# A change to a kernel

A Trainium2 kernel in raw Bass. Each change is traced through the code before it is run; then its result is given, and at the end why.

## The inputs

From the reference program:

~~~python
D_MODEL = 1024
BATCH = 1
SEQ = 256
DEPTH = 1
CHUNK = 64
N_META = 16
SB_BLOCK = 128
HEAD_DIM = 64
SB_HEADS = D_MODEL // 128
RW_HEADS = D_MODEL // 128
C_SB = SB_HEADS * HEAD_DIM
C_RW = RW_HEADS * HEAD_DIM
W_LORA = 64
A_LORA = 64
V_LORA = 32
G_LORA = 160
RW_COLS = 3 * C_RW + W_LORA + A_LORA + G_LORA
IN_COLS = 3 * C_SB + RW_COLS + 2 * D_MODEL
FFN_HIDDEN = ((8 * D_MODEL // 3 + 255) // 256) * 256
RMS_EPS = 1e-6
GN_EPS = 64e-5
GDN_HEADS = 4
GDN_DK = 128
GDN_DV = 128
HG_HEADS = 4
HG_DK = 128
HG_DV = 128
GDN_QK = GDN_HEADS * GDN_DK
GDN_V = GDN_HEADS * GDN_DV
HG_K = HG_HEADS * HG_DK
HG_V = HG_HEADS * HG_DV
D_MIX = GDN_V + HG_V
D_IN = 2 * GDN_QK + 2 * GDN_V + 2 * GDN_HEADS + 2 * HG_K + 2 * HG_V
CONV_K = 4
N_EXPERTS = 64
N_GROUPS = 8
TOPK_GROUPS = 4
TOP_K = 8
D_EXPERT = 256
D_SHARED = 256
ROUTE_SCALE = 2.5
MOE_BLOCK = 128
EPS = 1e-6
_drawn_inputs = setup_inputs
def setup_inputs(seed=0):
    out = dict(first_inputs(seed))
    for name, value in second_inputs(seed + 1).items():
        if name != "x":
            out[name + "_2"] = value
    return out
def setup_inputs(seed=0):
    import zlib
    import numpy as np
    out = dict(_drawn_inputs(seed))
    spreads = {}
    factors = {'ln_x_b': 2.996,
     'norm1_w_2': 4.291,
     'gdn_norm_w_2': 24.953,
     'hg_lb_2': 6.467,
     'hg_norm_w_2': 20.785,
     'final_norm_w_2': 8.74,
     'w_up': 2.712,
     'a0': 3.073,
     'norm2_w_2': 8.0,
     'router_bias_2': 6.68}
    for name, (base, spread) in spreads.items():
        noise = np.random.default_rng([zlib.crc32(name.encode()), seed]).standard_normal(out[name].shape)
        drawn = base * np.exp(spread * noise) if base else spread * noise
        out[name] = __import__('jax').numpy.asarray(drawn.astype(out[name].dtype))
    for name, factor in factors.items():
        out[name] = (out[name] * factor).astype(out[name].dtype)
    return out
~~~

## The kernel

This version passes the check below. Parts that the changes do not touch are left out, as marked.

~~~python
import numpy as np
import concourse.bass as bass
from concourse import mybir
from contextlib import ExitStack, nullcontext
F32 = mybir.dt.float32
F32R = mybir.dt.float32r
ALU = mybir.AluOpType
ACT = mybir.ActivationFunctionType
AX = mybir.AxisListType
P = 128
D = 1024
KD = D // P
N_META, SEQ = 16, 256
# ... lines 14 to 23 left out
T2 = SEQ
GH = 4
# ... lines 26 to 36 left out
    def __init__(self, nc, ctx, name, after=None):
        self.name = name
        self.sem = ctx.enter_context(nc.semaphore(name)) if after is None else after.sem
        self.first = self.value = 0 if after is None else after.value
    def count(self, n):
        return self.first + n
    def on(self, instruction, by=1):
        instruction.then_inc(self.sem, by)
        self.value += by
        return self.value
class Memory:
    def __init__(self, tensor, at, end):
        self.tensor, self.at, self.end = tensor, at, end
    def take(self, *shape):
        n = int(np.prod(shape))
        view = self.view(self.at, *shape)
        self.at += n
        assert self.at <= self.end, (self.at, self.end)
        return view
# ... lines 56 to 77 left out
def build(nc, a, out):
    ctx = ExitStack()
    with ctx:
# ... lines 81 to 89 left out
        def place_at(name, shape, at, dt=F32R):
            assert at % 8 == 0 and at + int(np.prod(shape[1:])) <= total
            return nc.alloc_sbuf_tensor_at(name, shape, dt, offset=BASE + 4 * at)
        bank = [ctx.enter_context(nc.psum_tensor(f"bank{i}", [P, 512], F32)) for i in range(8)]
# ... lines 94 to 96 left out
        ones = mem.take(P)
# ... lines 98 to 109 left out
        eps_rms, eps_gn, one_col = mem.take(1), mem.take(1), mem.take(1)
# ... lines 111 to 115 left out
        mod = mem.take(6 * KD)
# ... lines 117 to 119 left out
        def param(name, i=0):
            if name in ROWS0:
                r = ROWS0[name][0] + i
                return vec0[:, r:r + 1]
            r = ROWS1[name][0] + i
            return vec1[:, r:r + 1]
        pe_s = Signal(nc, ctx, "tensor_done")
        act_s = Signal(nc, ctx, "scalar_done")
        dve_s = Signal(nc, ctx, "vector_done")
# ... lines 129 to 133 left out
        V, S, G, T = nc.vector, nc.scalar, nc.gpsimd, nc.tensor
        def columns(w, a0, a1):
            return [(w[:, a0:a1].rearrange("(k p) c -> p k c", p=P), 0, a1 - a0)]
        plan = []
        w_in, w_in2 = a["w_in"][0], a["w_in_2"][0]
        edges = [0, 512, 1024, 1536, 2048, 2560, 3072, 3360]
        for c0, c1 in zip(edges, edges[1:]):
            plan.append((KD, c1 - c0, columns(w_in, c0, c1)))
        gate_slot = {}
        for i, c0 in enumerate((3360, 3872, 4384, 4896)):
# ... lines 144 to 148 left out
        RW_OUT = len(plan)
# ... lines 150 to 159 left out
        for n in range(0, FT, 4):
            rows = min(4, FT - n)
# ... lines 162 to 168 stand in the diff
            plan.append((KD, 512, columns(a["w_out_2"][0], 512 * n, 512 * n + 512)))
        ready_at, counts = [], [0] * RING
        for n, (_, _, parts) in enumerate(plan):
            counts[n % RING] += 16 * len(parts)
            ready_at.append(counts[n % RING])
        slot_freed = {}
        issued = [0]
        def slot(n):
            rows, width, _ = plan[n]
            return ring[:, n % RING, 0:rows * width].rearrange("p (k c) -> p k c", k=rows)
        def load_slots(sp, upto):
# ... lines 180 to 187 left out
        def await_slot(pe, n):
            pe.wait_ge(slot_ready[n % RING].sem, ready_at[n])
        CUT = 3
# ... lines 191 to 196 left out
        def project(sources, n, tiles, evacuate, first_slot, n_slots, parts, owner=lambda m: ("act", "dve")[m % 2], banks=8,
# ... lines 198 to 214 left out
            def operands(part):
# ... lines 216 to 219 left out
                s, c0, w, _ = tiles[i]
                rows = plan[s][0]
                return slot(s)[:, :, c0:c0 + w], w_hi[i % CUT][:, 0:rows, 0:w], w_lo[i % CUT][:, 0:rows, 0:w]
            with nc.Block() if block is None else nullcontext(block) as block:
                @block.sync
                def _(sp):
                    load_slots(sp, first_slot + n_slots + RING)
                    if "sp" in between:
                        between["sp"](sp)
                @block.scalar
                def _(act):
                    def cut(part):
                        if part[0] == "w":
                            await_slot(act, tiles[part[1]][0])
# ... lines 234 to 271 left out
                    def _(pool):
                        between["pool"](pool)
# ... lines 274 to 348 left out
        def put_in(engine, m, psum):
# ... lines 350 to 354 left out
            dst = (kT[:, m - 4, 0:T1] if m < 8 else vT[:, m - 8, :] if m < 12
# ... lines 356 to 538 left out
        two = lambda b: b[:, :].rearrange("p (a b) -> p a b", b=T2)
        MODC, ROUND = 512, 32
# ... lines 541 to 551 left out
        def ada_load(sp, slots, n):
            i = (n % ROUND) % len(slots)
            if n % ROUND >= len(slots):
                sp.wait_ge(s_ada.sem, n - len(slots) + 1)
            cb, k = n // KD, n % KD
            ada_ready[i].on(sp.dma_start(slots[i], a["w_ada_2"][0][k * P:k * P + P, cb * MODC:cb * MODC + MODC]), 16)
# ... lines 558 to 564 left out
        def ada_copy(act, slots, r, rows):
            act.wait_ge(s_ada.sem, ROUND * (r + 1))
            s_ada_row.on(S.activation(slots[0], rows[:, :], ACT.Copy))
# ... lines 568 to 585 left out
        IN_ATTENTION, IN_FRONT = 3, 16
        for i in range(4):
            slot_freed[gate_slot[i]] = s_side, SIDE.index(("gate", 4 * i + 3)) + 1
        slot_freed[SB_OUT] = s_side, SIDE.index(("part", KD - 1)) + 1
# ... lines 590 to 595 left out
        def side_tile(pe, t):
            kind, m = SIDE[t]
            n, col, x = (gate_slot[m // 4], m % 4, xnT) if kind == "gate" else (SB_OUT, m, y_sb)
            await_slot(pe, n)
            if IN_ATTENTION <= t < IN_FRONT:
                before = [i for i in range(IN_ATTENTION, t) if side_at[i] == side_at[t]]
                if before:
                    pe.wait_ge(s_sidec.sem, copied(before[-1]))
# ... lines 604 to 617 left out
            def _(pool):
                pool_s.on(G.memset(v_tok[:, 2, :], 0.0))
            @block.tensor
            def _(pe):
                for i, n in enumerate(NT_TOK):
                    for j in range(CT):
                        t = T.transpose(bank[i][0:n, j * P:j * P + P], vT[:, j, i * P:i * P + n], ident)
                    pe_s.on(t)
            @block.vector
            def _(dve):
                dve.wait_ge(pool_s.sem, pool_s.value)
                for i, n in enumerate(NT_TOK):
                    dve.wait_ge(pe_s.sem, pe_s.value - 2 + i)
                    dve_s.on(V.tensor_copy(v_tok[0:n, i, :], bank[i][0:n, :]))
# ... lines 632 to 644 left out
            def _(sp):
                for n in range(ROUND):
                    ada_load(sp, ada_w, n)
# ... lines 648 to 759 left out
            def _(sp):
                load_slots(sp, gate_slot[3] + 1)
            @block.gpsimd
            def _(pool):
                for ap in (vS[:, :, 0:CH], vS[:, :, CH + T1:CH + T1P], Q2[:, :, NCH - 1, :, :], K2[:, :, NCH - 1, :, :]):
                    pool.wait_ge(pool_s.sem, pool_s.on(G.memset(ap, 0.0)))
# ... lines 766 to 780 left out
            def _(act):
                for t in range(IN_ATTENTION, IN_ATTENTION + 5):
                    side_copy(act, t)
                act.wait_ge(dve_s.sem, dve_s.value)
                act_s.on(S.activation(sh[0:64, 8, :], sh[0:64, 8, :], ACT.Tanh))
                n = act_s.on(S.activation(g_in, g_in, ACT.Sigmoid))
# ... lines 787 to 849 left out
            def _(act):
                act.wait_ge(dve_s.sem, dve_s.value)
                act.wait_ge(act_s.sem, act_s.on(S.activation(grow, grow, ACT.Ln)))
                act_s.on(S.activation(grow, grow, ACT.Exp, scale=-0.5))
# ... lines 854 to 872 left out
            def _(act):
                for t in range(IN_ATTENTION + 8, IN_FRONT):
                    side_copy(act, t)
# ... lines 876 to 894 left out
        with nc.Block() as block:
            dve0, pe0, act0 = dve_s.value, pe_s.value, act_s.value
            @block.tensor
            def _(pe):
# ... lines 899 to 908 left out
                for ch in range(NCH):
                    if ch >= 2:
                        pe.wait_ge(act_s.sem, act0 + 2 * (ch - 1))
# ... lines 912 to 935 left out
        with nc.Block() as block:
            dve0, pe0, act0 = dve_s.value, pe_s.value, act_s.value
            @block.gpsimd
            def _(pool):
                for n in range(6):
                    for half in HALF:
                        pool.wait_ge(pool_s.sem, pool_s.on(G.tensor_copy(low2[half, n, :], lower[n][half, half])))
# ... lines 943 to 951 left out
            def _(act):
                for g in range(NCH):
                    act.wait_ge(pe_s.sem, pe0 + g + 1)
                    act_s.on(S.activation(L[:, group(g), :], four(bank[g]), ACT.Copy))
            @block.vector
            def _(dve):
                dve.wait_ge(pool_s.sem, pool_s.value)
                for g in range(NCH):
                    dve.wait_ge(act_s.sem, act0 + g + 1)
# ... lines 961 to 972 left out
            def _(act):
                for g in range(NCH):
                    act.wait_ge(pe_s.sem, pe0 + NCH + g + 1)
                    act_s.on(S.activation(Xs[:, group(g), :], four(bank[g]), ACT.Copy))
# ... lines 977 to 1008 left out
                def products(b, left, right):
                    for q in range(CT):
                        for half in HALF:
                            mm = T.matmul(b[half, q * CH:q * CH + CH], left(half, q), right(half, q), start=True, stop=True)
                    return mm
# ... lines 1014 to 1193 left out
        AT_HID = AT_FMEM + 12 * T2
# ... lines 1195 to 1199 left out
        parts = (x_hi, x_lo, [place_at(f"merge_w_hi{i}", [P, KD, P], AT_HID + i * D) for i in range(CUT)],
                 [place_at(f"merge_w_lo{i}", [P, KD, P], AT_HID + (CUT + i) * D) for i in range(CUT)])
# ... lines 1202 to 1228 left out
        def cut_piece(act, r):
            n, src = piece(r)
            await_slot(act, n)
# ... lines 1232 to 1292 left out
        with nc.Block() as block:
# ... lines 1294 to 1352 left out
            def _(act):
                act.wait_ge(s_normed.sem, s_normed.value)
            merged0 = dve_s.value
            project([y_rw[:, :, N_META:T1], None], T2,
                    [(RW_OUT, m * P, P, 0) for m in range(KD)] + [(W_OUT + m // 4, (m % 4) * P, P, 1) for m in range(KD)],
                    merge, RW_OUT, 3, parts, owner=lambda m: "dve", rows_from=KD, block=block,
# ... lines 1359 to 1367 left out
        LOW = KD * T2 + 12 * (3 + T2) + 5 * GH * T2
# ... lines 1369 to 1371 left out
        xT = hT[:, :, N_META:T1]
        low = Memory(second_kept, 0, LOW)
        ht = low.take(KD, T2)
        raw2 = low.take(12, 3 + T2)
        proj_b = low.take(5, GH, T2)
        gate_a, f_b, i_b, q_b, gate_b = (proj_b[:, i] for i in range(5))
        o_all = view(LOW, KD, T2)
# ... lines 1379 to 1407 left out
        s_x2lo = Signal(nc, ctx, "second_x_lo_ready", after=s_ryc)
        s_bahi = Signal(nc, ctx, "beta_gate_weights_split", after=s_st)
        s_strsq = Signal(nc, ctx, "stream_out_squares", after=s_state)
        s_stracc = Signal(nc, ctx, "stream_out_squares_added", after=s_lm)
        s_strn = Signal(nc, ctx, "stream_out_norm", after=s_w)
# ... lines 1413 to 1415 left out
        block = ffn_stack.enter_context(nc.Block())
        @block.sync
        def _(sp):
            load_slots(sp, W_IN2 + RING)
# ... lines 1420 to 1509 left out
        def _(pool):
# ... lines 1511 to 1518 left out
            for j in range(1, KD):
                pool.wait_ge(s_strsq.sem, s_strsq.count(j + 1))
# ... lines 1521 to 1523 left out
        def second_gains_dve(dve):
            c0 = ROWS0["norm1_w_2"][0]
# ... lines 1526 to 1548 left out
        def second_norm_act(act):
# ... lines 1550 to 1558 left out
            s_root2.on(S.activation(rs_in, bank[0][:, 0:T2], ACT.Sqrt, bias=eps_in, scale=1.0 / D))
            for m in range(KD):
# ... lines 1561 to 1567 stand in the diff
        MIX2 = (total - AT_MIX2) // 8 * 8
        m2 = Memory(place_at("mixer2_memory", [P, MIX2], AT_MIX2, F32), 0, MIX2)
        qkv = m2.take(12, T2)
        gcB = m2.take(GH, T2)
        beB = m2.take(GH, T2)
# ... lines 1573 to 1575 left out
        ealog = m2.take(1)
        row_t = m2.take(T2)
# ... lines 1578 to 1584 stand in the diff
        s_silu2 = Signal(nc, ctx, "conv_silu")
        s_sqr = Signal(nc, ctx, "qk_squares")
        s_ssq = Signal(nc, ctx, "qk_square_sums")
        s_qln = Signal(nc, ctx, "qk_log_sums")
# ... lines 1589 to 1594 left out
        s_wide = Signal(nc, ctx, "rows_spread")
        s_widec = Signal(nc, ctx, "rows_spread_copied")
        s_cols = Signal(nc, ctx, "rows_turned")
# ... lines 1598 to 1605 stand in the diff
                for i in range(2):
# ... lines 1607 to 1610 left out
                s_ba.on(mm)
# ... lines 1612 to 1626 stand in the diff
                pe.wait_ge(s_qln.sem, 4)
                for i, rows in enumerate((rows_g, rows_b)):
                    for h in range(GH):
# ... lines 1630 to 1636 stand in the diff
                        t = T.transpose(bank[6][:, (2 * i + c) * GH:(2 * i + c) * GH + GH], rows[0:GH, c * P:c * P + P], ident[0:GH, 0:GH])
                s_cols.on(t)
        def front_act(act, m):
# ... lines 1640 to 1655 stand in the diff
                s_row_act.on(S.activation(rows_g[0:GH, :], rows_g[0:GH, :], ACT.Exp, scale=-1.0))
                act.wait_ge(s_row_act.sem, 3)
                s_row_act.on(S.activation(rows_g[0:GH, :], rows_g[0:GH, :], ACT.Ln, bias=one_col[0:GH, :]))
# ... lines 1659 to 1669 stand in the diff
                s_bound.on(S.activation(e_hg, e_hg, ACT.Exp))
                act.wait_ge(s_qln.sem, 4)
# ... lines 1672 to 1683 stand in the diff
                        if j == 3:
                            s_conv.on(V.tensor_scalar(qkv[:, c, :], raw2[:, c, 3:3 + T2], w, None, ALU.mult))
                        else:
# ... lines 1687 to 1713 stand in the diff
                s_bound.on(V.reciprocal(lb1, lb1))
                dve.wait_ge(s_bound.sem, s_bound.count(6))
# ... lines 1716 to 1727 stand in the diff
                dve.wait_ge(s_row_dve.sem, 1)
                s_row_dve.on(V.tensor_tensor(rows_g[0:GH, :], rows_g[0:GH, :], t, ALU.add))
                dve.wait_ge(s_row_dve.sem, 2)
# ... lines 1731 to 1752 stand in the diff
# ... lines 1753 to 1762 left out
        Xc, Tc, Lc, LMc = (small_of(LM2, 256 * i, B32) for i in range(4))
        WWc, W5, W6 = small_of(WW2, 0, B32), small_of(WW2, 256, B32), small_of(WW2, 512, 64)
# ... lines 1765 to 1774 left out
        with nc.Block() as block:
# ... lines 1776 to 1782 stand in the diff
# ... lines 1783 to 1792 left out
# ... lines 1793 to 1800 stand in the diff
                    for c in range(2):
                        dve_s.on(V.tensor_scalar(Dm[:, 2 * h + c, :], gcB[:, h, c * P:c * P + P], cols[:, c, h:h + 1], 0.0,
# ... lines 1803 to 1819 left out
            def _(dve):
                dve.wait_ge(act_s.sem, act0 + 1)
# ... lines 1822 to 1840 left out
            def _(pe):
                pe.wait_ge(dve_s.sem, marks["n2"])
                for q in range(2):
# ... lines 1844 to 1849 stand in the diff
# ... lines 1850 to 1855 left out
                dve.wait_ge(dve_s.sem, dve_s.on(V.tensor_tensor(Tc, Lc, wide(near_lower[:, 0, :], ALL, 2 * GH), ALU.mult)))
# ... lines 1857 to 1862 stand in the diff
                    act_s.on(S.activation(L2[:, 4 * q:4 * q + 4, :], pair(bank[q]), ACT.Copy))
            @block.gpsimd
            def _(pool):
                pool_s.on(G.memset(Tm2[0:64, :, 0:64], 0.0))
                pool.wait_ge(dve_s.sem, marks["cut"])
                pool.wait_ge(pe_s.sem, marks["turned"] + 1)
                pool_s.on(G.memset(X2, 0.0))
        s_lm2 = Signal(nc, ctx, "delta_level_blocks")
# ... lines 1871 to 1885 stand in the diff
                    n, g = todo2[i]
                    if i >= 2:
                        dve.wait_ge(s_w2.sem, i - 1)
                    s_lm2.on(V.tensor_tensor(LMc[:, part_of(g), :], Lc[:, part_of(g), :], wide(near_lower[:, n, :], ALL, 4), ALU.mult))
# ... lines 1890 to 1903 stand in the diff
                    s_grown.on(V.tensor_copy(Tm2[b, :, b], Tc[b]))
# ... lines 1905 to 1907 left out
            def _(pe):
                def products(to, left, right, g):
                    for q in range(4):
                        for b in B:
                            mm = T.matmul(to[b, q * B32:q * B32 + B32], left[b, 4 * g + q, :], right[b, 4 * g + q, :], start=True, stop=True)
                    return mm
                def block_product(i):
# ... lines 1915 to 1958 stand in the diff
                        act.wait_ge(s_xw2.sem, i - 1)
                    s_wc2.on(S.activation(WWc[:, part_of(g), :], compact(bank[g]), ACT.Copy))
# ... lines 1961 to 1964 left out
                for lo, hi in ((B[0], B[1]), (B[2], B[3])):
                    s_far2c.on(S.activation(X2[lo, :, hi], strip(bank[0], B32)[lo], ACT.Copy, scale=-1.0))
                act.wait_ge(s_far2.sem, s_far2.count(3))
# ... lines 1968 to 1973 stand in the diff
# ... lines 1974 to 1981 left out
        with nc.Block() as block:
            @block.sync
            def _(sp):
                for n in range(ROUND + 22, ROUND + 30):
                    ada_load(sp, ada_w2, n)
# ... lines 1987 to 2006 left out
            def _(pe):
                turn(pe, 0)
            @block.tensor
            def _(pe):
                pe.wait_ge(dve_s.sem, marks["rhs"])
                for h in range(GH):
                    mm = T.matmul(bank[0][:, h * P:h * P + P], X2[:, 2 * h, :], RR[:, h, :], start=True, stop=True)
                pe_s.on(mm)
# ... lines 2015 to 2032 left out
            def _(act):
                act.wait_ge(pe_s.sem, pe_s.value - 1)
                act_s.on(S.activation(S2, pair(bank[1]), ACT.Copy))
                s_gate_a.on(S.activation(q_sig, mats(q_b), ACT.Sigmoid))
                turned(act, 0)
# ... lines 2038 to 2046 left out
            def _(dve):
                dve.wait_ge(s_gate_a.sem, s_gate_a.count(2))
                for h in range(GH):
                    s_gate_d.on(V.tensor_scalar(f_b[:, h, :], f_b[:, h, :], lb1[:, h:h + 1], lb[:, h:h + 1], ALU.mult, ALU.add))
            @block.vector
            def _(dve):
                dve.wait_ge(pe_s.sem, pe_s.value)
                vt = vtok.rearrange("p (h c) t -> p h c t", c=2)
                dve.wait_ge(dve_s.sem, dve_s.on(V.tensor_tensor(RR, vt[:, :, 1, :], pair(bank[3]), ALU.subtract)))
# ... lines 2056 to 2080 left out
            def _(pe):
                pe.wait_ge(s_gate_a.sem, s_gate_a.count(4))
                turn(pe, 1)
            @block.vector
            def _(dve):
                for h in range(GH):
                    s_gate_d.on(V.tensor_scalar(kB[:, h, :], kB[:, h, :], lb1[:, h:h + 1], None, ALU.mult))
                dve.wait_ge(s_gate_a.sem, s_gate_a.count(3))
                s_gate_d.on(V.tensor_tensor(mats(q_b), mats(q_b), q_sig, ALU.mult))
# ... lines 2090 to 2099 left out
        def gated_norm(o, sq, norm, gate, gain, dst, per_head, beside={}):
            with nc.Block() as block:
                @block.vector
                def _(dve):
                    dve_s.on(V.tensor_tensor(sq, o, o, ALU.mult))
# ... lines 2105 to 2126 left out
                def _(dve):
# ... lines 2128 to 2131 left out
                    dve.wait_ge(dve_s.sem, dve_s.on(V.tensor_tensor(dst, dst, gate, ALU.mult)))
# ... lines 2133 to 2152 left out
        def rest_of_round(sp):
            for n in range(ROUND + 30, 2 * ROUND):
                ada_load(sp, ada_w2, n)
            sp.wait_ge(s_ada_turn.sem, 2)
# ... lines 2157 to 2168 stand in the diff
        s_qk = Signal(nc, ctx, "level_operands")
# ... lines 2170 to 2176 left out
        with nc.Block() as block:
            @block.sync
            def _(sp):
                for n in range(2 * ROUND + 6, 3 * ROUND):
                    ada_load(sp, ada_w2, n)
            @block.vector
            def _(dve):
# ... lines 2184 to 2234 left out
                c0 = ROWS0["norm2_w_2"][0]
# ... lines 2236 to 2238 left out
            def _(act):
# ... lines 2240 to 2252 left out
                act.wait_ge(s_a.sem, 4)
# ... lines 2254 to 2261 stand in the diff
            def _(pool):
                for r in range(1, 5):
# ... lines 2264 to 2268 left out
            def _(pe):
# ... lines 2270 to 2274 left out
                    s_a.on(mm)
# ... lines 2276 to 2281 stand in the diff
                for m in range(2 * GH):
# ... lines 2283 to 2296 left out
                for t in range(NEAR, 7):
# ... lines 2298 to 2300 left out
                    near_products(Kb[t % 2], Qb[t % 2], bank[2 + t % 2])
# ... lines 2302 to 2307 stand in the diff
                    T.matmul(bank[6 + h // 2][:, o + P:o + T2], itok[:, 2 * h, :], cross[:, h, :], start=True, stop=False)
# ... lines 2309 to 2312 left out
            def _(act):
                act.wait_ge(s_a.sem, 10)
                for q in range(2):
                    act_s.on(S.activation(oB[:, 2 * q:2 * q + 2, :], two(bank[6 + q]), ACT.Copy))
# ... lines 2317 to 2349 left out
        take = lambda name, shape, dt: ctx.enter_context(nc.sbuf_tensor(name, shape, dt))
# ... lines 2351 to 2496 left out
        with nc.Block() as block:
            @block.vector
            def _(dve):
                marks["late squares"] = dve_s.on(V.tensor_tensor(wsq, oB, oB, ALU.mult))
            @block.scalar
            def _(act):
                s_lnhi.on(S.activation(out2_hi[:, 0:GH, :], o_all[:, 0:GH, :], ACT.Copy))
            @block.vector
            def _(dve):
                dve.wait_ge(s_lnhi.sem, s_lnhi.count(1))
                s_olo.on(V.tensor_tensor(out2_lo[:, 0:GH, :], o_all[:, 0:GH, :], out2_hi[:, 0:GH, :].bitcast(F32), ALU.subtract), GH)
            @block.tensor
            def _(pe):
                pe.wait_ge(dve_s.sem, marks["late squares"])
                for h in range(GH):
                    mm = T.matmul(bank[7][:, 0:T2], ones, wsq[:, h, :], start=(h == 0), stop=(h == GH - 1))
                marks["late sum"] = pe_s.on(mm)
            mixed0 = dve_s.value
            project([None], T2, [(W_OUT2 + m // 4, (m % 4) * P, P, 0) for m in range(KD)], mixer_out, W_OUT2, 2,
# ... lines 2516 to 2518 left out
                    owner=lambda m: "dve", late={0: s_olo}, block=block, together=3,
# ... lines 2520 to 2587 left out
        with nc.Block() as block:
# ... lines 2589 to 2942 left out
            def _(dve):
                def rest_of(n):
# ... lines 2945 to 2947 left out
                    V.tensor_tensor(w_lo[:, n % 4, :], raw_w[:, k % RAW, :], w_hi[:, n % 4, :].bitcast(F32),
                                    ALU.subtract).then_inc(s_lo.sem, 1)
# ... lines 2950 to 2961 left out
                def hidden_lo(e):
                    dve.wait_ge(s_hhi.sem, e + 1)
                    V.tensor_tensor(hid_lo[:, :, :].rearrange("p f t -> p (f t)"), esig,
                                    hid_hi[:, :, :].rearrange("p f t -> p (f t)").bitcast(F32), ALU.subtract).then_inc(s_hlo.sem, 1)
                def got_lo(i, q):
                    dve.wait_ge(s_got_hi.sem, 4 * i + q + 1)
                    dve.wait_ge(s_got_p.sem, 4 * i + q + 1)
                    V.tensor_tensor(xm_lo[:, 2 * q:2 * q + 2, :], pair_dims(bank[GOT_BANK[q]])[:, :, 0:P],
                                    xm_hi[:, 2 * q:2 * q + 2, :].bitcast(F32), ALU.subtract).then_inc(s_got_lo.sem, 1)
                def out_lo(half, ready):
                    cut = slice(half * 512, half * 512 + 512)
                    dve.wait_ge(s_yhi.sem, ready + half)
                    V.tensor_tensor(y_lo[:, cut], bank[5 + half][:, :], y_hi[:, cut].bitcast(F32), ALU.subtract).then_inc(s_ylo.sem, 1)
# ... lines 2975 to 3155 left out
            def _(sp):
                for c in range(2):
                    sp.wait_ge(s_last.sem, tail_at["out"][c])
                    stored.on(sp.dma_start(out[0, c * P:c * P + P, :], tail_x[:, c, :]), 16)
                sp.wait_ge(stored.sem, stored.value)
# ... lines 3161 to 3179 left out
~~~

## The check

Each version is built for the chip and then run in the instruction-level simulator with its race detector on. The run must end, and the outputs must be finite and agree with the reference within bounds. A version can fail by a data race, a semaphore race, a deadlock, NaN or inf, wrong values, a read of memory that it has not written, or a refusal by the build. The simulator fills memory that was never written with NaN and refuses most reads of bytes that still belong to an earlier tile.

## Change 1, to the kernel above

~~~diff
--- before.py
+++ after.py
@@ -162,7 +162,7 @@
             plan.append((rows, D, [(a["w_ffn_out"][0][n * P:(n + rows) * P, :].rearrange("(k p) c -> p k c", p=P), 0, D)]))
         W_IN2 = len(plan)
         edges2 = [0, 512, 1024, 1536, 2048]
-        for c0 in [0, 512, 1024, 1536, 2056, 2568, 3080, 3592]:
+        for c0 in [0, 512, 1024, 2056, 2568, 3080, 1536, 3592]:
             plan.append((KD, 512, columns(w_in2, c0, c0 + 512)))
         W_OUT2 = len(plan)
         for n in range(2):
@@ -1561,7 +1561,7 @@
                 act.wait_ge(s_t2.sem, s_t2.count(m + 1))
                 s_x2hi.on(S.activation(x2_hi[:, m, :], ht[:, m, :], ACT.Identity, bias=mod[:, m:m + 1]))
         def put_in2(engine, m, psum):
-            dst = raw2[:, m, 3:3 + T2] if m < 12 else proj_b[:, (m - 12) // 4, m % 4, :]
+            dst = raw2[:, m, 3:3 + T2] if m < 12 else proj_b[:, 1 + (m - 12) // 4, m % 4, :]
             if engine is nc.scalar:
                 return S.activation(dst, psum, ACT.Copy)
             return V.tensor_copy(dst, psum)
@@ -1578,7 +1578,31 @@
         ada_w2 = [m2.take(MODC) for _ in range(6)]
         B32 = 32
         near, near_lower = m2.take(6, B32), m2.take(5, B32)
-        assert m2.at <= MIX2
+        x2_low = m2.take(GH, T2)
+        x2_row = lambda k: x2_low[:, k, :] if k < GH else o_all[:, k, :]
+        s_x2 = Signal(nc, ctx, "second_x_rows")
+        s_late = Signal(nc, ctx, "late_gate_tile")
+        s_latec = Signal(nc, ctx, "late_gate_tile_copied")
+        LATE_GATE = W_IN2 + 6
+        LATE_BANK = (7, 4, 5, 4, 4, 6, 7, 6)
+        for i in range(2):
+            slot_freed[LATE_GATE + i] = s_late, 4 * (i + 1)
+        late_steps = iter([(t, k) for t in range(8) for k in range(KD)])
+        def late_gate_steps(pe, count):
+            for _ in range(count):
+                t, k = next(late_steps)
+                if k == 0:
+                    await_slot(pe, LATE_GATE + t // 4)
+                    before = [i for i in range(t) if LATE_BANK[i] == LATE_BANK[t]]
+                    if before:
+                        pe.wait_ge(s_latec.sem, before[-1] + 1)
+                mm = T.matmul(bank[LATE_BANK[t]][:, 0:T2], slot(LATE_GATE + t // 4)[:, k, (t % 4) * P:(t % 4) * P + P], x2_row(k),
+                              start=(k == 0), stop=(k == KD - 1))
+                if k == KD - 1:
+                    s_late.on(mm)
+        def late_gate_copy(act, t):
+            act.wait_ge(s_late.sem, t + 1)
+            s_latec.on(S.activation((gate_a, gate_b)[t // 4][:, t % 4, :], bank[LATE_BANK[t]][:, 0:T2], ACT.Copy))
         two = lambda b: b[:, :].rearrange("p (a b) -> p a b", b=T2)
         s_conv = Signal(nc, ctx, "conv_taps")
         s_csig = Signal(nc, ctx, "conv_sigmoid")
@@ -1598,8 +1622,13 @@
         act_in2, dve_in2 = act_s.value, dve_s.value
         pair_of = lambda ap, p: ap[:, 2 * p:2 * p + 2, :]
         raw_of = lambda p: raw2[:, 2 * p:2 * p + 2, 0:T2]
-        SUMS_AT = {6: 0, 9: 1, 22: 2, 23: 3}
-        LOGS_AT = {20: (0, 1), 24: (2, 3)}
+        CONV_AT = {3: 0, 6: 1, 8: 2, 11: 3, 13: 4, 16: 5}
+        CSIG_AT = {m + 1: p for m, p in CONV_AT.items()}
+        SILU_AT = {m + 2: p for m, p in CONV_AT.items()}
+        SQUARE_AT = {m + 3: p for m, p in CONV_AT.items() if p < 4}
+        SUMS_AT = {8: 0, 11: 1, 13: 2, 19: 3}
+        SUMS_BANK = (6, 7, 5, 6)
+        LOGS_AT = {18: (0, 1, 2), 20: (3,)}
         def front_pe(pe, m):
             if m == 1:
                 pe.wait_ge(s_bahi.sem, s_bahi.count(2))
@@ -1612,15 +1641,16 @@
             if m in SUMS_AT:
                 p = SUMS_AT[m]
                 pe.wait_ge(s_sqr.sem, p + 1)
-                if p >= 2:
-                    pe.wait_ge(s_qln.sem, p - 1)
+                if p == 3:
+                    pe.wait_ge(s_qln.sem, 1)
                 for i in range(2):
-                    mm = T.matmul(bank[6 + p % 2][:, i * T2:i * T2 + T2], ones, raw2[:, 2 * p + i, 0:T2], start=True, stop=True)
+                    mm = T.matmul(bank[SUMS_BANK[p]][:, i * T2:i * T2 + T2], ones, raw2[:, 2 * p + i, 0:T2], start=True, stop=True)
                 s_ssq.on(mm)
-            if m == 16:
+            if m == 19:
                 pe.wait_ge(s_stracc.sem, s_stracc.count(KD - 1))
-                s_strn.on(T.matmul(bank[5][:, 0:T2], ones, ht[:, 0, :], start=True, stop=True))
-            if m == 28:
+                pe.wait_ge(s_qln.sem, 2)
+                s_strn.on(T.matmul(bank[7][:, 0:T2], ones, ht[:, 0, :], start=True, stop=True))
+            if m == 21:
                 pe.wait_ge(s_strn.sem, s_strn.count(2))
                 pe.wait_ge(s_row_dve.sem, 4)
                 pe.wait_ge(s_beta.sem, 1)
@@ -1630,7 +1660,7 @@
                         mm = T.matmul(bank[(6, 7, 5, 4)[2 * i + h // 2]][:, (h % 2) * T2:(h % 2) * T2 + T2], row_sel[0:GH, h, :],
                                       rows[0:GH, :], start=True, stop=True)
                     s_wide.on(mm)
-            if m == 31:
+            if m == 23:
                 pe.wait_ge(s_widec.sem, 2)
                 for i, rows in enumerate((rows_g, rows_b)):
                     for c in range(2):
@@ -1640,16 +1670,23 @@
             if m == 3:
                 act.wait_ge(s_ba.sem, 1)
                 s_beta.on(S.activation(rows_b[0:GH, :], bank[4][0:GH, 0:T2], ACT.Sigmoid))
-            if 4 <= m <= 19 and (m - 4) % 3 == 0:
-                p = (m - 4) // 3
+            if 1 <= m < 5:
+                for j in (2 * m - 2, 2 * m - 1):
+                    s_x2.on(S.activation(x2_row(j), ht[:, j, :], ACT.Identity, bias=mod[:, j:j + 1]))
+            if m in SQUARE_AT:
+                p = SQUARE_AT[m]
+                act.wait_ge(s_silu2.sem, p + 1)
+                s_sqr.on(S.activation(raw_of(p), pair_of(qkv, p), ACT.Square))
+            if m in CSIG_AT:
+                p = CSIG_AT[m]
                 act.wait_ge(s_conv.sem, 8 * (p + 1))
                 s_csig.on(S.activation(raw_of(p), pair_of(qkv, p), ACT.Sigmoid))
-            if 8 <= m < 12:
-                for j in (2 * m - 16, 2 * m - 15):
-                    if j == 0:
-                        act.wait_ge(s_x2lo.sem, s_x2lo.count(KD))
-                    s_strsq.on(S.activation(ht[:, j, :], xT[:, j, :], ACT.Square))
-            if m == 19:
+            if 5 <= m < 13:
+                j = m - 5
+                if j == 0:
+                    act.wait_ge(s_x2lo.sem, s_x2lo.count(KD))
+                s_strsq.on(S.activation(ht[:, j, :], xT[:, j, :], ACT.Square))
+            if m == 18:
                 s_row_act.on(S.activation(ealog[0:GH, :], alog, ACT.Exp))
                 s_row_act.on(S.activation(rows_g[0:GH, :], bank[4][0:GH, T2:2 * T2], ACT.Abs, bias=dtb))
                 act.wait_ge(s_row_act.sem, 2)
@@ -1659,11 +1696,16 @@
             if m in LOGS_AT:
                 for p in LOGS_AT[m]:
                     act.wait_ge(s_ssq.sem, p + 1)
-                    s_qln.on(S.activation(raw_of(p), two(bank[6 + p % 2]), ACT.Ln, bias=eps_rms))
+                    s_qln.on(S.activation(raw_of(p), two(bank[SUMS_BANK[p]]), ACT.Ln, bias=eps_rms))
             if m == 20:
                 act.wait_ge(s_strn.sem, s_strn.count(1))
-                s_strn.on(S.activation(ht[:, 1, :], bank[5][:, 0:T2], ACT.Ln, bias=eps_rms, scale=1.0 / D))
-            if m == 25:
+                s_strn.on(S.activation(ht[:, 1, :], bank[7][:, 0:T2], ACT.Ln, bias=eps_rms, scale=1.0 / D))
+            if m == 22:
+                act.wait_ge(s_wide.sem, 2)
+                for i, dst in enumerate((gcB, beB)):
+                    for q in range(2):
+                        s_widec.on(S.activation(dst[:, 2 * q:2 * q + 2, :], two(bank[(6, 7, 5, 4)[2 * i + q]]), ACT.Copy))
+            if m == 21:
                 act.wait_ge(s_strn.sem, s_strn.count(2))
                 s_strn.on(S.activation(ht[:, 1, :], ht[:, 1, :], ACT.Exp, scale=-0.5))
                 act.wait_ge(s_bound.sem, s_bound.count(3))
@@ -1672,12 +1714,15 @@
                 for i in range(2):
                     s_qrs.on(S.activation(raw2[:, 4 * i:4 * i + 4, 0:T2], raw2[:, 4 * i:4 * i + 4, 0:T2], ACT.Exp, scale=-0.5))
         def front_dve(dve, m):
-            if 3 <= m <= 18 and m % 3 == 0:
-                p = m // 3 - 1
+            if m in SILU_AT:
+                p = SILU_AT[m]
+                dve.wait_ge(s_csig.sem, p + 1)
+                s_silu2.on(V.tensor_tensor(pair_of(qkv, p), pair_of(qkv, p), raw_of(p), ALU.mult))
+            if m in CONV_AT:
+                p = CONV_AT[m]
                 if p == 0:
                     dve.wait_ge(pool_s.sem, pool_marks["pad"])
-                dve.wait_ge(act_s.sem, act_in2 + p + 1)
-                dve.wait_ge(dve_s.sem, dve_in2 + p + 1)
+                dve.wait_ge(act_s.sem, act_in2 + 2 * p + 2)
                 for j in (3, 2, 1, 0):
                     for c in (2 * p, 2 * p + 1):
                         w = param("conv_w_2", 12 * j + c)
@@ -1687,27 +1732,20 @@
                             dve.wait_ge(s_conv.sem, s_conv.value - 1)
                             s_conv.on(V.scalar_tensor_tensor(out=qkv[:, c, :], in0=raw2[:, c, j:j + T2], scalar=w,
                                                              in1=qkv[:, c, :], op0=ALU.mult, op1=ALU.add))
-            if 5 <= m <= 20 and (m - 5) % 3 == 0:
-                p = (m - 5) // 3
-                dve.wait_ge(s_csig.sem, p + 1)
-                s_silu2.on(V.tensor_tensor(pair_of(qkv, p), pair_of(qkv, p), raw_of(p), ALU.mult))
-                if p < 4:
-                    dve.wait_ge(s_silu2.sem, p + 1)
-                    s_sqr.on(V.tensor_tensor(raw_of(p), pair_of(qkv, p), pair_of(qkv, p), ALU.mult))
-            if m == 19:
+            if m == 17:
                 r0 = ROWS0["hg_lb_2"][0]
                 a0_, a1_ = vec0[:, r0:r0 + GH], vec0[:, r0 + GH:r0 + 2 * GH]
                 s_bound.on(V.tensor_tensor(lb, a0_, a1_, ALU.max))
                 dve.wait_ge(s_bound.sem, s_bound.count(1))
                 s_bound.on(V.tensor_tensor(e_hg[:, 0:GH], a0_, lb, ALU.subtract))
                 s_bound.on(V.tensor_tensor(e_hg[:, GH:2 * GH], a1_, lb, ALU.subtract))
-            if m == 23:
+            if m == 2:
                 for i in range(6):
                     u = ident if i == 0 else upper[i - 1]
                     V.tensor_reduce(near[:, i, :], u.rearrange("p (j c) -> p c j", c=B32), AX.X, ALU.add)
                 for i in range(5):
                     V.tensor_reduce(near_lower[:, i, :], lower[i].rearrange("p (j c) -> p c j", c=B32), AX.X, ALU.add)
-            if m == 26:
+            if m == 22:
                 dve.wait_ge(s_bound.sem, s_bound.count(4))
                 s_bound.on(V.tensor_tensor(lb1, e_hg[:, 0:GH], e_hg[:, GH:2 * GH], ALU.add))
                 dve.wait_ge(s_bound.sem, s_bound.count(5))
@@ -1716,12 +1754,7 @@
                 s_bound.on(V.tensor_tensor(lb, e_hg[:, 0:GH], lb1, ALU.mult))
                 dve.wait_ge(s_bound.sem, s_bound.count(7))
                 s_bound.on(V.tensor_scalar(lb1, lb, -1.0, 1.0, ALU.mult, ALU.add))
-            if m in (29, 30):
-                dve.wait_ge(s_strn.sem, s_strn.count(3))
-                for j in range(4 * (m - 29), 4 * (m - 29) + 4):
-                    V.scalar_tensor_tensor(out=xT[:, j, :], in0=xT[:, j, :], scalar=param("norm_final", j), in1=ht[:, 1, :],
-                                           op0=ALU.mult, op1=ALU.mult)
-            if m == 21:
+            if m == 19:
                 t = row_t[0:GH, :]
                 dve.wait_ge(s_row_act.sem, 4)
                 s_row_dve.on(V.tensor_scalar(t, bank[4][0:GH, T2:2 * T2], dtb, 0.0, ALU.add, ALU.max))
@@ -1731,22 +1764,18 @@
                 s_row_dve.on(V.tensor_scalar(t, rows_g[0:GH, :], ealog[0:GH, :], -1.0, ALU.mult, ALU.mult))
                 dve.wait_ge(s_row_dve.sem, 3)
                 s_row_dve.on(V.tensor_tensor_scan(rows_g[0:GH, :], reset128[0:GH, :], t, 0.0, ALU.mult, ALU.add))
-            if m == 27:
+            if m == 22:
                 dve.wait_ge(s_qrs.sem, 1)
                 s_qkn.on(V.scalar_tensor_tensor(out=qkv[:, 0:4, :], in0=qkv[:, 0:4, :], scalar=P ** -0.5,
                                                 in1=raw2[:, 0:4, 0:T2], op0=ALU.mult, op1=ALU.mult))
-            if m == 28:
+            if m == 23:
                 dve.wait_ge(s_qrs.sem, 2)
                 s_qkn.on(V.tensor_tensor(qkv[:, 4:8, :], qkv[:, 4:8, :], raw2[:, 4:8, 0:T2], ALU.mult))
-            if m == 30:
-                dve.wait_ge(s_wide.sem, 2)
-                for i, dst in enumerate((gcB, beB)):
-                    for q in range(2):
-                        s_widec.on(V.tensor_copy(dst[:, 2 * q:2 * q + 2, :], two(bank[(6, 7, 5, 4)[2 * i + q]])))
-            if m == 31:
+            if m == 23:
                 dve.wait_ge(s_cols.sem, 1)
                 dve_s.on(V.tensor_copy(cols, bank[6][:, 0:4 * GH].rearrange("p (a b) -> p a b", b=GH)))
-        project([None], T2, [(W_IN2 + m // 4, (m % 4) * P, P, 0) for m in range(32)], put_in2, W_IN2, 8,
+        project([None], T2, [(W_IN2 + m // 4, (m % 4) * P, P, 0) for m in range(24)], put_in2, W_IN2, 6,
+                owner=lambda m: "act", parts=
                 (x2_hi, x2_lo, w2_hi, w2_lo), banks=4, late={0: s_x2lo}, block=block, together=2,
                 between={"pe": front_pe, "act": front_act, "dve": front_dve,
                          "act_first": second_norm_act, "dve_first": second_norm_dve})
@@ -1776,7 +1805,7 @@
             pe0, act0, dve0 = pe_s.value, act_s.value, dve_s.value
             @block.sync
             def _(sp):
-                for n in range(ROUND, ROUND + 22):
+                for n in range(ROUND, ROUND + 6):
                     ada_load(sp, ada_w2, n)
             @block.tensor
             def _(pe):
@@ -1793,8 +1822,10 @@
                 for h in range(GH):
                     t = T.transpose(bank[6][:, h * P:h * P + P], k2[:, h, 0:P], ident)
                 pe_s.on(t)
-                for n in range(ROUND, ROUND + 16):
-                    ada_use(pe, ada_w2, n, bank[7])
+                pe.wait_ge(s_x2.sem, KD)
+                late_gate_steps(pe, KD)
+                pe.wait_ge(act_s.sem, act0 + 5)
+                late_gate_steps(pe, 7)
             @block.vector
             def _(dve):
                 for h in range(GH):
@@ -1844,6 +1875,7 @@
                     for i in range(4):
                         t = T.transpose(bank[q][:, i * P:i * P + P], X2[:, 4 * q + i, :], ident)
                     pe_s.on(t)
+                late_gate_steps(pe, 9)
             marks["turned"] = pe_s.value - 1
             @block.vector
             def _(dve):
@@ -1857,6 +1889,8 @@
                 dve_s.on(V.tensor_tensor(Tc, wide(near[:, 0, :], ALL, 2 * GH), Tc, ALU.subtract))
             @block.scalar
             def _(act):
+                for t in range(2):
+                    late_gate_copy(act, t)
                 for q in range(2):
                     act.wait_ge(pe_s.sem, marks["turned"] + q)
                     act.wait_ge(dve_s.sem, marks["lower", q])
@@ -1871,15 +1905,21 @@
         s_w2 = Signal(nc, ctx, "delta_block_times_inverse")
         s_wc2 = Signal(nc, ctx, "delta_block_times_inverse_copied")
         s_xw2 = Signal(nc, ctx, "delta_corrections")
-        s_x2 = Signal(nc, ctx, "delta_inverse_updated")
+        s_inv2 = Signal(nc, ctx, "delta_inverse_updated")
         s_grown = Signal(nc, ctx, "delta_inverse_spread", after=s_sum2)
         s_far2 = Signal(nc, ctx, "delta_far_products", after=s_root2)
         s_far2c = Signal(nc, ctx, "delta_far_products_copied", after=s_x2hi)
         todo2 = [(n, g) for n in range(1, 5) for g in range(2)]
         part_of = lambda g: slice(4 * g, 4 * g + 4)
         compact = lambda b: b[:, 0:4 * B32].rearrange("p (m c) -> p m c", c=B32)
+        second_half = lambda b: b[:, T2:2 * T2]
         strip = lambda b, w: b[:, 0:2 * GH * w].rearrange("p (m c) -> p m c", c=w)
         with nc.Block() as block:
+            @block.sync
+            def _(sp):
+                for n in range(ROUND + 6, ROUND + 22):
+                    ada_load(sp, ada_w2, n)
+                load_slots(sp, len(plan))
             @block.vector
             def _(dve):
                 def mask(i):
@@ -1890,14 +1930,16 @@
                 def update(i):
                     n, g = todo2[i]
                     dve.wait_ge(s_xw2.sem, i + 1)
-                    s_x2.on(V.tensor_tensor(Xc[:, part_of(g), :], Xc[:, part_of(g), :], compact(bank[2 + g]), ALU.subtract))
-                    s_x2.on(V.tensor_tensor(Tc[:, part_of(g), :], Tc[:, part_of(g), :], compact(bank[4 + g]), ALU.subtract))
+                    s_inv2.on(V.tensor_tensor(Xc[:, part_of(g), :], Xc[:, part_of(g), :], compact(bank[2 + g]), ALU.subtract))
+                    s_inv2.on(V.tensor_tensor(Tc[:, part_of(g), :], Tc[:, part_of(g), :], compact(second_half(bank[2 + g])), ALU.subtract))
+                    V.scalar_tensor_tensor(out=xT[:, i, :], in0=xT[:, i, :], scalar=param("norm_final", i), in1=ht[:, 1, :],
+                                           op0=ALU.mult, op1=ALU.mult)
                 for i in range(len(todo2) + 2):
                     if i < len(todo2):
                         mask(i)
                     if i >= 2:
                         update(i - 2)
-                dve.wait_ge(s_x2.sem, 2 * len(todo2))
+                dve.wait_ge(s_inv2.sem, 2 * len(todo2))
                 for b in B:
                     s_grown.on(V.tensor_copy(X2[b, :, b], Xc[b]))
                 for b in B[0:2]:
@@ -1915,44 +1957,51 @@
                     n, g = todo2[i]
                     pe.wait_ge(s_lm2.sem, i + 1)
                     if i >= 2:
-                        pe.wait_ge(s_x2.sem, 2 * (i - 1))
+                        pe.wait_ge(s_inv2.sem, 2 * (i - 1))
                         pe.wait_ge(s_wc2.sem, i - 1)
                     s_w2.on(products(bank[g], LMc, Xc, g))
                 def corrections(i):
                     n, g = todo2[i]
                     pe.wait_ge(s_wc2.sem, i + 1)
                     if i >= 2:
-                        pe.wait_ge(s_x2.sem, 2 * (i - 1))
+                        pe.wait_ge(s_inv2.sem, 2 * (i - 1))
                     products(bank[2 + g], Tc, WWc, g)
-                    s_xw2.on(products(bank[4 + g], WWc, Tc, g))
+                    s_xw2.on(products(second_half(bank[2 + g]), WWc, Tc, g))
                 for i in range(len(todo2) + 1):
                     if i < len(todo2):
                         block_product(i)
                     if i >= 1:
                         corrections(i - 1)
-                pe.wait_ge(s_x2.sem, 2 * len(todo2))
+                        for n in range(ROUND + 2 * i - 2, ROUND + 2 * i):
+                            ada_use(pe, ada_w2, n, bank[7])
+                late_gate_steps(pe, 2)
+                pe.wait_ge(s_inv2.sem, 2 * len(todo2))
                 for m in range(2 * GH):
                     for lo, hi in ((B[0], B[1]), (B[2], B[3])):
                         mm = T.matmul(bank[6][lo, m * B32:m * B32 + B32], L2[hi, m, lo], Xc[hi, m, :], start=True, stop=True)
                 s_far2.on(mm)
+                late_gate_steps(pe, 2)
                 pe.wait_ge(s_far2c.sem, s_far2c.count(2))
                 for m in range(2 * GH):
                     T.matmul(bank[1][B[1], m * B32:m * B32 + B32], W5[B[0], m, :], Tc[B[0], m, :], start=True, stop=True)
                     for lo in (B[0], B[2]):
                         mm = T.matmul(bank[0][lo, m * B32:m * B32 + B32], Tc[lo, m, :], W5[lo, m, :], start=True, stop=True)
                 s_far2.on(mm)
+                late_gate_steps(pe, 2)
                 pe.wait_ge(s_grown.sem, s_grown.count(7))
                 pe.wait_ge(s_far2c.sem, s_far2c.count(4))
                 low_, high_ = slice(0, 64), slice(64, P)
                 for m in range(2 * GH):
                     mm = T.matmul(bank[2][low_, m * 64:m * 64 + 64], L2[high_, m, low_], X2[high_, m, high_], start=True, stop=True)
                 s_far2.on(mm)
+                late_gate_steps(pe, 2)
                 pe.wait_ge(s_far2c.sem, s_far2c.count(5))
                 for m in range(2 * GH):
                     mm = T.matmul(bank[3][low_, m * 64:m * 64 + 64], Tm2[low_, m, low_], W6[low_, m, :], start=True, stop=True)
                 s_far2.on(mm)
             @block.scalar
             def _(act):
+                late_gate_copy(act, 2)
                 for i, (n, g) in enumerate(todo2):
                     act.wait_ge(s_w2.sem, i + 1)
                     if i >= 2:
@@ -1968,6 +2017,7 @@
                 s_far2c.on(S.activation(W6[0:64], strip(bank[2], 64)[0:64], ACT.Copy))
                 act.wait_ge(s_far2.sem, s_far2.count(4))
                 s_far2c.on(S.activation(X2[0:64, :, 64:P], strip(bank[3], 64)[0:64], ACT.Copy, scale=-1.0))
+                late_gate_copy(act, 3)
         AT_LATE = 7 * GH * T2
         late_mem = Memory(m2b.tensor, AT_LATE, MIX2B)
         kB, bcum, q_sig = late_mem.take(GH, T2), late_mem.take(GH, T2), late_mem.take(2 * GH, P)
@@ -2157,12 +2207,16 @@
             for n in range(2 * ROUND, 2 * ROUND + 6):
                 ada_load(sp, ada_w2, n)
         def end_of_round(pe):
+            late_gate_steps(pe, KD)
             for n in range(ROUND + 24, 2 * ROUND):
                 ada_use(pe, ada_w2, n, bank[7])
             ada_turn(pe, ada_w2, 1, bank[6])
+        def end_of_round_act(act):
+            ada_copy(act, ada_w2, 1, bank[7])
+            late_gate_copy(act, 4)
         gated_norm(oAh, WW2.rearrange("p a b c -> p (a b c)").rearrange("p (h t) -> p h t", h=GH), gcB, gate_a,
                    lambda h: param("gdn_norm_w_2"), o_all[:, 0:GH, :], True,
-                   beside={"sync": rest_of_round, "tensor": end_of_round, "scalar": lambda act: ada_copy(act, ada_w2, 1, bank[7]),
+                   beside={"sync": rest_of_round, "tensor": end_of_round, "scalar": end_of_round_act,
                            "vector": lambda dve: ada_add(dve, 1, bank[6]), "gpsimd": clear_operands})
         s_e = Signal(nc, ctx, "level_exponents")
         s_ee = Signal(nc, ctx, "level_decays")
@@ -2254,8 +2308,12 @@
                 for h in (0, 64):
                     s_far.on(S.activation(acc[h:h + B32, :, h + B32:h + 64],
                                           bank[1][h:h + B32, 0:2 * GH * B32].rearrange("p (m c) -> p m c", c=B32), ACT.Copy))
+                late_gate_copy(act, 5)
                 for t in range(4, 7):
                     decays(t)
+                    if t == 5:
+                        late_gate_copy(act, 6)
+                late_gate_copy(act, 7)
                 ada_copy(act, ada_w2, 2, bank[5])
                 act_s.on(S.activation(o_all[:, GH:2 * GH, :], gate_b, ACT.Sigmoid))
             @block.gpsimd
@@ -2276,6 +2334,7 @@
                 def pieces(i):
                     for n in range(2 * ROUND + 4 * i, 2 * ROUND + 4 * i + 4):
                         ada_use(pe, ada_w2, n, bank[5])
+                    late_gate_steps(pe, 3)
                 near_products(flat(kB), flat(q_b), bank[3])
                 pieces(0)
                 pe.wait_ge(s_qk.sem, 2)
@@ -2302,6 +2361,7 @@
                     pieces(t + 1)
                 pe.wait_ge(s_far.sem, s_far.count(4))
                 pe.wait_ge(s_acc.sem, 8)
+                pe.wait_ge(s_latec.sem, 8)
                 for h in range(GH):
                     o = (h % 2) * T2
                     T.matmul(bank[6 + h // 2][:, o:o + P], itok[:, 2 * h, :], acc[:, 2 * h, :], start=True, stop=True)
~~~

### Trace

1. Hunks in order.
 - The plan puts columns 1536 (gate_a) seventh, next to 3592 (gate_b).
 - `put_in2` shifts by one `proj_b` row.
 - New: `x2_low`, `s_x2`, `s_late`, `s_latec`, the step iterator, and `LATE_BANK` 7,4,5,4,4,6,7,6.
 - The front hooks are rescheduled for 24 tiles, all evacuated by ScalarE. Squares move to ScalarE, and the `gcB`/`beB` copies move there too.
 - Round-1 `ada_load`/`ada_use` move one block later.
 - The inverse corrections move from banks 4,5 to the upper halves of banks 2,3. The old `s_x2` becomes `s_inv2`. The `xT` scaling moves into `update`.
 - Late gate steps and copies go into five places, and a final `s_latec` wait is added before the output matmuls.

2. Does the column order match the destinations? Tiles 0-11 take 0, 512, 1024 into `raw2`. Tiles 12-15 take 2056 into index 1 (`f_b`), 16-19 take 2568 into `i_b`, and 20-23 take 3080 into `q_b`. Plan entries W_IN2+6 and +7 hold 1536 and 3592, and `(gate_a, gate_b)[t // 4]` sends tiles 0-3 and 4-7 there. The match is exact.

3. Is the call legal? `owner=..., parts=` followed by the tuple on the next line is a keyword argument, and only keywords follow.

4. Does the iterator come out even? It holds 64 steps. The use is 8+7 (first block), 9 (turn block), 2+2+2+2 (levels), 8 (`end_of_round`) and 3 per `pieces`. `pieces(i)` covers four ada items and a round has 32, so 8 calls give 24. The total is 15+9+8+8+24 = 64. Tile ends fall at 8, 16, 24, 32, 40, 48, 56 and 64.

5. Source rows. `x2_row(j)` is written from `ht` with the same `bias=mod` as `x2_hi`, at m=1..4, two rows each, so `s_x2` reaches 8 = KD. The first read follows `pe.wait_ge(s_x2.sem, KD)`. `ht[:, 0]` is overwritten by Square at m=5, after `s_x2lo.count(KD)`, so VectorE's low-part reads are over. Rows 4-7 live in `o_all[:, 4:8]`; the first gated norm's dst is `o_all[:, 0:GH]`, and the upper half is written by the Sigmoid of `gate_b` after `late_gate_copy(act, 7)`. That copy waits for `s_late` 8, hence for the last matmul. The placement of `m2b` and of later buffers against `x2_low` is left out.

6. Front convolution chain. All evacuations are now on ScalarE, so `act_in2 + 2p + 2` means tiles 0..2p+1: 2 for p=0, 8 for p=3, 12 for p=5. For p=3: conv at DVE hook 11, sigmoid at ACT 12 after `s_conv` 32, silu at DVE 13 after `s_csig` 4, square at ACT 14 after `s_silu2` 4, sum at PE 19 after `s_sqr` 4. For p=0 the hooks are 3, 4, 5, 6, 8. Square overwrites `raw_of(p)` only after silu has read it.

7. Front banks. Sums use 6,7,5,6. At PE 19, p=3 re-enters bank 6 after `s_qln` 1 (log of p=0, ACT 18). The stream norm enters bank 7 after `s_qln` 2. At PE 21 the spread waits for `s_strn.count(2)`, which is the ACT read of bank 7, for `s_qln` 4, covering banks 5 and 6, and for `s_row_dve` 4, covering bank 4. At PE 23, bank 6 is rewritten after `s_widec` 2, exactly the two `gcB` copies from banks 6 and 7.

8. Can the hooks block each other? PE 19 needs ACT 18; ACT 18 needs `s_ssq` 3 from PE 13. ACT 20 needs PE 19; PE 21 needs ACT 20 and DVE 19; ACT 22 needs PE 21; PE 23 needs ACT 22. There is no backward edge by hook number. The interleaving of hooks with evacuations in `project` is left out. The former PE 31 wait on DVE 30 had the same one-tile distance within a pair, though on another engine.

9. Bounds: DVE 17 brings 3, ACT 21 brings 4, DVE 22 brings 5 to 8. The removed `s_strn.count(3)` wait guarded the `xT` scaling; that work now runs in a later Block, after the one in which ACT 21 wrote `ht[:, 1]`. `update` runs for i=0..7, so all eight rows of `xT` are scaled once. Whether hidden lines reuse `ht` in between cannot be read.

10. Ada round 1. The first block loads 0-5 with no slot wait. The level block loads 6-21, needing `s_ada` up to item 16 of the round. The loop at i=1..8 uses 2i-2 and 2i-1, items 0-15, so the last load is satisfied. Bank 7 held late tile 0, and its copy happens in the preceding Block, so ada accumulation starts on a free bank.

11. Ring. In `project` the loads stop at W_IN2+6+RING, needing slots up to W_IN2+5 only. `load_slots(sp, len(plan))` in the level block can at most need `s_late` 4 if RING is 3; step 32 falls in that same block's PE stream, which does not wait for these loads. No cycle there.

12. Corrections in halves. Columns 0:128 and 256:384 of bank 2+g hold separate start/stop products, with nothing accumulated across them. VectorE reads after `s_xw2` i+1, which follows both products. PE rewrites that bank at i+2 after `s_inv2` 2(i+1), the completion of both subtractions. While VectorE reads bank 2+g, PE writes the other one. The Trainium skill's PSUM page makes bank × quadrant the unit of collision, and these waits cover the whole bank.

13. Late banks. Tile 1 (bank 4) spans two PE bodies; `act0 + 5` precedes it, and what the fifth increment copied is hidden. Tile 2 (bank 5) is copied first in the level block, and bank 5 is no longer used there. Tile 3 waits for `s_latec` 2, tile 4 for 4, tile 6 for 1, tile 7 for 6. Bank 6 in the far products precedes tile 5. Tile 6 in bank 7 comes a Block after `ada_copy(act, ada_w2, 1, bank[7])`. Tile 4 in the gated norm uses bank 4; that block's sum banks are hidden.

14. Does copy 5 before `decays(4)` stall PE? Tile 5 ends at 8 steps of this block, in `pieces(2)`. By the `pieces(t + 1)` pattern this sits at t=1, needing no decay from 4 up. Tile 6 ends at 16 steps, in `pieces(5)` at t=4; copy 6 comes after `decays(5)`. Tile 7 starts in `pieces(5)`, needing copy 5 only, and ends in `pieces(7)` at t=6, after `decays(6)` has been issued. It closes without a cycle. The output matmuls into banks 6 and 7 wait for `s_latec` 8.

15. Weighing. No fault follows from the printed lines. The riskiest new access is late tiles 5-7 in banks 6 and 7 beside the output accumulation, closed by `pe.wait_ge(s_latec.sem, 8)`. The residual risk is hidden placement of `x2_low`, the lifetime of `ht[:, 1]`, and hidden uses of bank 4. The forecast is that the version passes.

Verdict before the run: it passes the check (chance of passing: 75 in 100).

### Result

The version failed with a data race.

~~~text
RaceCondition: Single-core race (core 0)
READ(mixer2_kept_4662) without proper synchronization with prior op WRITE(mixer2_kept_4662) which is Activation instruction #460, but this READ is only synchronized with Activation instructions through #459.
Prior Instruction I-9610 : ACT Activation wait:S[late_gate_tile]>=8 out=[dt.float32@mixer2_kept_4662_set+10020:[[12324, 128], [1, 256]]] in=[dt.float32@bank6_set:[[512, 128], [1, 256]], 0, 1, 0] func=ActivationFunctionType.Copy  update:S[late_gate_tile_copied]++1
Current Instruction I-9613 : ACT Activation out=[dt.float32@mixer2_kept_4662_set+11300:[[12324, 128], [1, 1024]]] in=[dt.float32@mixer2_kept_4662_set+9252:[[12324, 128], [1, 1024]], 0, 1, 0] func=ActivationFunctionType.Sigmoid  update:S[scalar_done]++1
~~~

## Trying a fix

The current instruction, I-9613, is the ScalarE Sigmoid of `gate_b`: it reads 1024 floats from 9252. The prior one, I-9610, #460, is the copy of late tile 7: its output starts at 10020 = 9252 + 3 * 256, the last row of `gate_b`. Its wait for `late_gate_tile` 8 orders it behind the matmuls, but nothing makes the Sigmoid wait for its write; only #459 and earlier are covered. Change 1 set this off by adding `late_gate_copy(act, 7)` to the Sigmoid's own block. Step 5 used that copy to protect `o_all` from PE's reads and took queue order for the rest. A repair has to supply a wait for `s_latec` 8 on ScalarE. Directly before the Sigmoid, it leaves `ada_copy` unheld and covers all four rows. The printed copies into `gate_a` end in an earlier block.

~~~diff
--- before.py
+++ after.py
@@ -2316,4 +2316,5 @@
                 late_gate_copy(act, 7)
                 ada_copy(act, ada_w2, 2, bank[5])
+                act.wait_ge(s_latec.sem, 8)
                 act_s.on(S.activation(o_all[:, GH:2 * GH, :], gate_b, ACT.Sigmoid))
             @block.gpsimd
~~~

Each of the eight copies raises `s_latec` once, so 8 is reached exactly when tile 7's write completes, and the Sigmoid then reads four finished rows. The copy is issued earlier on the same queue and waits only for matmuls that need no later ScalarE work, so no cycle arises. No space or other count changes. What remains is a second fault behind the first, in the output matmuls, the second norm or the final values; the run had already passed most of the rescheduled code. Chance of passing: 87 in 100.

The patched version passed the check.

The pass confirms that the missing wait was the fault and that no second one stood behind it in the check; the patched version was not run on a chip. The patch cures: `s_latec` reaches 8 only with the eighth copy, the one that the message leaves uncovered. It takes back no part of the change. The try's "has to" was too strict: a ScalarE wait for a count raised only after that copy would order the pair as well. That the copy's matmuls need no later ScalarE work rests in part on left-out lines of the TensorE body; the run, which ended, bears it out. Directly after `late_gate_copy(act, 7)` the wait would also order the pair, but hold `ada_copy` too.

## Why change 1 failed

The rule comes from the message: the checker does not accept issue order on one engine as ordering a read after a write. The wait in `ada_copy`, between the two, is on `s_ada` and does not prove that the copy completed. Before the change, gate tiles were evacuated inside `project`, in an earlier Block, so this Block held no printed write of `gate_b`.

Chip harm is unclear and not run. The Trainium skill's VectorE page reports stale same-engine reads without a semaphore, and a stale ScalarE accumulator output used as the next op's `scale`. It says that one intervening VectorE op removes the hazard. Here the activation in `ada_copy` intervenes, but it is a ScalarE op, so that finding does not settle the case.

The trace in hindsight. Step 5 met both lines. It said that the upper half of `o_all` is "written by the Sigmoid of `gate_b` after `late_gate_copy(act, 7)`", and used this only to protect the rows that TensorE reads. For those rows the argument holds, because the copy waits for `s_late` 8. The Sigmoid's input, `gate_b`, was never tested.

Step 14 went through the same ScalarE sequence looking only for cycles. Step 15 named `pe.wait_ge(s_latec.sem, 8)` as closing the late tiles in banks 6 and 7 against the output matmuls, which it does, but that wait is on TensorE and orders nothing for the Sigmoid. Its sentence "No fault follows from the printed lines" was false, and its list of residual risks left out this pair.

The printed code was enough. After `late_gate_copy(act, 7)` come `ada_copy`, whose wait is `act.wait_ge(s_ada.sem, ROUND * (r + 1))`, and then the Sigmoid, with no wait on `s_latec`. Neighbouring ScalarE code does wait on its own results, as in `act.wait_ge(s_row_act.sem, 2)`. The patched version does the same for the late copies.

The count of 64 late steps in step 4 agrees with the code.

To carry over. When a change moves a buffer's writes onto the same engine and into the same Block as its reader, look for an explicit drain by that engine, or for a wait by it that proves the last write complete: on that write's own semaphore, or on a count that is raised only after the write completes. A wait by another engine, or an unrelated wait in between, need not supply it.
